# A change to a kernel

A Trainium2 kernel in raw Bass. Each change is traced through the code before it is run; then its result is given, and at the end why.

## The inputs

From the reference program:

~~~python
D_MODEL = 1024
BATCH = 1
SEQ = 128
DEPTH = 2
DEC_BATCH = 1
DEC_SEQ = 512
PAST_LEN = 128
GRID_W = 64
N_MIXERS = 2
N_DA = (DEPTH + 1) // 2
N_MLA = DEPTH // 2
DA_HEADS = 8
DA_HEAD_DIM = 64
DA_V_DIM = 2 * DA_HEAD_DIM
MLA_HEADS = 16
MLA_Q_LORA = 512
MLA_KV_LORA = 256
MLA_NOPE = 64
MLA_ROPE = 32
MLA_QK_DIM = MLA_NOPE + MLA_ROPE
MLA_V_DIM = 64
PEER_HEADS = 8
PEER_N_KEYS = 128
PEER_N_EXPERTS = PEER_N_KEYS * PEER_N_KEYS
PEER_KEY_DIM = 256
PEER_HALF = PEER_KEY_DIM // 2
PEER_TOPK = 16
Q_BLOCK = 128
TOK_BLOCK = 128
ROPE_BASE = 10000.0
EPS = 1e-6
kernel_name = "hybrid_diffattn_mla_peer_prefix_dit_step"
~~~

The reference program's inputs, by name, type and shape:

~~~text
x_prompt: float32 [1, 128, 1024]
x_sample: float32 [1, 512, 1024]
cache_da_k: float32 [1, 1, 128, 16, 64]
cache_da_v: float32 [1, 1, 128, 8, 128]
cache_mla_ckv: float32 [1, 1, 128, 256]
cache_mla_kpe: float32 [1, 1, 128, 32]
c: float32 [1, 1024]
c_ctx: float32 [1024]
norm1: float32 [2, 1024]
norm2: float32 [2, 1024]
ada_w: float32 [2, 1024, 6144]
ada_b: float32 [2, 6144]
da_wq: float32 [1, 1024, 1024]
da_wk: float32 [1, 1024, 1024]
da_wv: float32 [1, 1024, 1024]
da_wo: float32 [1, 1024, 1024]
da_q_norm: float32 [1, 64]
da_k_norm: float32 [1, 64]
da_lq1: float32 [1, 64]
da_lk1: float32 [1, 64]
da_lq2: float32 [1, 64]
da_lk2: float32 [1, 64]
da_subln: float32 [1, 128]
mla_wdq: float32 [1, 1024, 512]
mla_qa_norm: float32 [1, 512]
mla_wuq: float32 [1, 512, 1536]
mla_wdkv: float32 [1, 1024, 288]
mla_kv_norm: float32 [1, 256]
mla_wukv: float32 [1, 256, 2048]
mla_q_norm: float32 [1, 96]
mla_k_norm: float32 [1, 96]
mla_wo: float32 [1, 1024, 1024]
peer_wq: float32 [2, 1024, 2048]
peer_keys: float32 [2, 8, 2, 128, 128]
peer_u: float32 [2, 16384, 1024]
peer_v: float32 [2, 16384, 1024]
~~~

## The kernel

This version passes the check below. Parts that the changes do not touch are left out, as marked.

~~~python
from contextlib import ExitStack
import numpy as np
import concourse.bass as bass
from concourse import mybir
F32 = mybir.dt.float32
F32R = mybir.dt.float32r
U32 = mybir.dt.uint32
F16 = mybir.dt.float16
ALU = mybir.AluOpType
ACT = mybir.ActivationFunctionType
AX = mybir.AxisListType.X
P = 128
# ... lines 13 to 19 left out
HDA, DDA, VDA = 8, 64, 128
HM, DN, DR, DV = 16, 64, 32, 64
# ... lines 22 to 29 left out
TB = T // P
# ... lines 31 to 36 left out
N_FIRST, N_MID, N_LATE = 4, 16, 24
# ... lines 38 to 42 left out
def mixed(nc, cst, inp, outs, g_dram, x_dram):
    es = ExitStack()
    sems = {}
    def sem(name):
        if name not in sems:
            sems[name] = es.enter_context(nc.semaphore(name))
        return sems[name]
# ... lines 50 to 62 left out
    iota = sb(es, "iota", [P, P])
    rsq = sb(es, "rsq", [P, 3, TB, 16])
# ... lines 65 to 68 left out
    ones, ident, rot_da, rot_pe = (consts[:, k, :] for k in range(4))
# ... lines 70 to 96 left out
    def modulation(ring, lam_in, indT, mrow):
        with nc.Block() as block:
            @block.sync
            def _(sp):
# ... lines 101 to 103 left out
                for name, t in (("norms", norms), ("gains", gains), ("lam_in", lam_in),
                                ("consts", consts), ("ada_b", ada_b), ("ind", ind), ("iota", iota),
# ... lines 106 to 157 left out
    def norm(l, half, sq):
        n = f"norm{half}_"
        on_act = (0, 1, 2, 3, 4, 6)
        with nc.Block() as block:
            @block.scalar
            def _(act):
                for k in on_act:
                    act.activation(sq[:, k, :], xT[:, k, :], ACT.Square).then_inc(sem(n + "sq"), 1)
                act.wait_ge(sem(n + "mm"), 1)
                act.activation(small[:, 0:TB], ps[:, 0:TB, 0], ACT.Sqrt, bias=eps[:], scale=1.0 / D).then_inc(sem(n + "sd"), 1)
                for k in range(DC):
                    for c, a, b in SEG:
                        act.wait_ge(sem(n + "v"), 4 + 2 * k + c)
                        act.activation(hT[:, k, a:b], hT[:, k, a:b], ACT.Identity,
                                       bias=mod[:, l, 24 * half + k, c:c + 1])
            @block.tensor
            def _(pe):
                for j in range(4):
                    pe.wait_ge(sem(n + "pair"), j + 1)
                    for tb in range(TB):
                        mm = pe.matmul(ps[:, tb, 0:1], sq[:, 2 * j, tb * P:(tb + 1) * P], ones[:, 0:1],
# ... lines 179 to 181 left out
                for tb in range(TB):
# ... lines 183 to 186 left out
            def _(v):
# ... lines 188 to 195 left out
                v.reciprocal(small[:, 8:8 + TB], small[:, 0:TB]).then_inc(r, 1)
# ... lines 197 to 202 left out
    def diff_qkv(ring, indT, qT, kT, V, rsq, cos, sin, scr, abuf):
# ... lines 204 to 206 left out
        with nc.Block() as block:
# ... lines 208 to 224 left out
            def _(pe):
                def column_sums(m):
                    pe.wait_ge(sem("ad_acc"), 2 * DC * (m + 1))
                    for nb in range(2):
                        for c in range(2):
                            at = 256 + 4 * (m // 2) + 2 * nb + c
                            mm = pe.matmul(ps[:, 1 + 2 * (m % 2), at:at + 1], acc[m % 2][:, c, nb * P:(nb + 1) * P],
                                           ones[:, 0:1], start=True, stop=True)
# ... lines 233 to 250 left out
                def turn_sd():
                    pe.wait_ge(sem("sd_a"), 2)
                    for tb in range(TB):
# ... lines 254 to 285 left out
            def _(act):
# ... lines 287 to 294 left out
                for i in range(16):
                    which, nb = divmod(i, 8)
                    act.wait_ge(sem("qk_mm"), i + 1)
                    act.activation((qT, kT)[which][:, nb, 0:T], bank2(2 * (i % 2)), ACT.Identity,
                                   scale=gains[:, which:which + 1]).then_inc(sem("qk_a"), 1)
                    if i >= 2:
                        act.wait_ge(sem("sq_mm"), i - 1)
                    act.activation(scr[:, 1 + i % 2, :], bank2(2 * (i % 2)), ACT.Square).then_inc(sem("qk_a"), 1)
                    if i >= 1:
                        swap(i - 1)
                    if i == 8:
                        act.wait_ge(sem("sq_mm"), 8)
                        act.activation(sd_q, bank2(4, T, 16), ACT.Sqrt, bias=eps[0:16], scale=1.0 / DDA)\
# ... lines 308 to 311 left out
                act.activation(sd_k, bank2(4, T, 16), ACT.Sqrt, bias=eps[0:16], scale=1.0 / DDA).then_inc(sem("sd_a"), 1)
# ... lines 313 to 323 left out
            def _(v):
# ... lines 325 to 358 left out
                v.reciprocal(rsq[:, 0], ps[:, 5, 256:256 + 16 * TB].rearrange("p (b h) -> p b h", h=16)).then_inc(sem("rs_v"), 1)
# ... lines 360 to 376 left out
    def diff_attention(qT, kT, V, rsq, oT, pr, pT, zall):
        items = [(hd, qb) for hd in range(HDA) for qb in range(TB)]
        def width(qb):
            return T if qb < 4 else TP
        with nc.Block() as block:
# ... lines 382 to 385 left out
            def _(pe):
# ... lines 387 to 408 left out
                def values(w):
# ... lines 410 to 414 left out
                    for k, kb in enumerate(blocks):
# ... lines 416 to 426 left out
            def _(v):
# ... lines 428 to 431 left out
                def at(w, k):
# ... lines 433 to 435 left out
                def maxima(w):
                    hd, qb = items[w]
                    n, z = width(qb), z_(w)
                    for c in range(2):
                        v.wait_ge(sem("da_s"), 2 * w + c + 1)
                        v.tensor_reduce(z[:, c:c + 1], bank2(2 * c, n), AX, ALU.max).then_inc(s, 1)
                        v.wait_ge(s, at(w, 2 * c + 1))
                        v.tensor_scalar(z[:, 2 + c:3 + c], z[:, c:c + 1], rsq[:, 1, qb, 2 * hd + c:2 * hd + c + 1],
                                        None, ALU.mult).then_inc(s, 1)
                def weights(w):
# ... lines 446 to 449 left out
                    v.wait_ge(s, at(w, 5))
                    v.scalar_tensor_tensor(z[:, 8:9], z[:, 7:8], lam[:, 4:5], zall[:, qb, hd:hd + 1], ALU.mult, ALU.mult).then_inc(s, 1)
                    p0, p1 = pr[:, w % 3, 0, 0:n], pr[:, w % 3, 1, 0:n]
                    v.wait_ge(s, at(w, 6))
# ... lines 454 to 460 left out
            def _(act):
                def exps(w):
                    hd, qb = items[w]
                    n = width(qb)
                    z = small[:, 16 * (w % 2):16 * (w % 2) + 16]
                    if w >= 3:
                        act.wait_ge(sem("da_t"), w - 2)
                    for c in range(2):
                        act.wait_ge(sem("da_w"), 2 * c + 2 if w == 0 else 7 * w - 1 + 2 * c)
                        act.activation(pr[:, w % 3, c, 0:n], bank2(2 * c, n), ACT.Exp, bias=z[:, 2 + c:3 + c],
                                       scale=rsq[:, 2, qb, 2 * hd + c:2 * hd + c + 1],
                                       accum_out=z[:, 5:6] if c else zall[:, qb, hd:hd + 1]).then_inc(sem("da_exp"), 1)
# ... lines 473 to 483 left out
                for w in range(len(items) + 3):
                    if w < len(items):
                        exps(w)
# ... lines 487 to 490 left out
    def diff_out(ring, oT, zall, j0, nxt, sq, rinv, hi, lo, wh, wl):
        n = "wo_"
        sums = ps[:, 2, 0:TB * HDA]
        parts = ((0, 0, 320), (0, 320, TS), (1, TS, T))
        with nc.Block() as block:
# ... lines 496 to 501 left out
            def _(pe):
                def spread(h):
                    if h >= 2:
                        pe.wait_ge(sem("sub_v"), h - 1)
                    for tb in range(TB):
                        at = tb * HDA + h
                        mm = pe.matmul(bank2(4 + 2 * (h % 2))[:, tb * P:(tb + 1) * P], rinv[:, at:at + 1].to_broadcast([P, P]),
                                       ident, start=True, stop=True)
                    mm.then_inc(sem("sub_bc"), 1)
                for h in range(HDA):
                    pe.wait_ge(sem("sub_sq"), h + 1)
                    for tb in range(TB):
                        at = tb * HDA + h
                        mm = pe.matmul(sums[:, at:at + 1], sq[:, h % 2, tb * P:(tb + 1) * P], ones[:, 0:1], start=True, stop=True)
# ... lines 516 to 535 left out
            def _(act):
# ... lines 537 to 544 left out
                for h in range(HDA):
                    if h >= 2:
                        act.wait_ge(sem("sub_mm"), h - 1)
                    act.activation(sq[:, h % 2, :], oT[:, h, :], ACT.Square).then_inc(sem("sub_sq"), 1)
# ... lines 549 to 551 left out
                act.activation(rinv[:], rinv[:], ACT.Sqrt, scale=1.0 / VDA).then_inc(sem("sub_sd"), 1)
# ... lines 553 to 654 left out
    def mla_compress(ring, cqT, ckvT, kpeT, kpe_sq, kpe_rot, cq_ms, cos, sin, scr, abuf, acc):
# ... lines 656 to 658 left out
        with nc.Block() as block:
# ... lines 660 to 676 left out
            def _(pe):
                def squares(i):
                    which, nb = parts[i]
                    pe.wait_ge(sem("cmp_a"), evicted[i])
                    product(pe, bank2(4 if which == "q" else 6), ones, scr[:, 1 + i % 2, :], nb == 0,
                            nb == (3 if which == "q" else 1)).then_inc(sem("cmp_sq"), 1)
                def column_sums(m):
                    pe.wait_ge(sem("ad_acc"), 2 * DC * (m + 1))
                    for nb in range(2):
                        for c in range(2):
                            at = 256 + 4 * ((m - N_MID) // 2) + 2 * nb + c
                            mm = pe.matmul(ps[:, 1 + 2 * (m % 2), at:at + 1], acc[:, m % 2, c, nb * P:(nb + 1) * P],
                                           ones[:, 0:1], start=True, stop=True)
                    mm.then_inc(sem("ad_sum"), 1)
                for i, (which, nb) in enumerate(parts):
# ... lines 692 to 715 left out
            def _(act):
                for i, (which, nb) in enumerate(parts):
                    act.wait_ge(sem("cmp_mm"), i + 1)
                    src = bank2(2 * (i % 2))
                    if i == 2:
# ... lines 721 to 723 left out
                        act.activation(kpe_rot[:], kpeT[:], ACT.Identity, scale=gains[0:DR, 11:12]).then_inc(sem("kpe_a"), 1)
                        act.activation(kpe_sq[:], kpeT[:], ACT.Square).then_inc(sem("kpe_a"), 1)
                        act.wait_ge(sem("cmp_sq"), 2)
                        act.activation(scr[:, 3, :], bank2(6), ACT.Sqrt, bias=eps[:], scale=1.0 / KL).then_inc(sem("cmp_sd"), 1)
# ... lines 728 to 730 left out
                    act.activation(dst, src, ACT.Identity, scale=gains[:, g:g + 1]).then_inc(sem("cmp_a"), 1)
                    if i >= 5:
                        act.wait_ge(sem("cmp_sq"), i - 2)
                    elif i in (3, 4):
                        act.wait_ge(sem("cmp_sq"), 2)
                    act.activation(scr[:, 1 + i % 2, :], src, ACT.Square).then_inc(sem("cmp_a"), 1)
                act.wait_ge(sem("cmp_sq"), 6)
                act.activation(cq_ms[:], bank2(4), ACT.Identity, bias=eps[:], scale=1.0 / QL)
# ... lines 739 to 787 left out
    def mla_heads(g, ring, indT, cqT, ckvT, kpe_sq, kpe_rot, cq_ms, qT, kT, V, rsq, cos, sin, scr, xk, qp, turns):
# ... lines 789 to 796 left out
        slot = {step: 2 * (k % 2) for k, step in enumerate(steps)}
        cols = lambda kind: TK if kind == "k" else T
        with nc.Block() as block:
# ... lines 800 to 807 left out
            def _(pe):
# ... lines 809 to 838 left out
                product(pe, bank2(6, TK, 16), ones[0:DR, 0:16], kpe_sq[:], True, False)
                for k, i in enumerate(steps):
                    at = slot[i]
                    if k >= 2:
                        free(k)
                    if not isinstance(i, int):
                        b = int(i[-1])
                        pe.wait_ge(sem(n + "a"), evicted[b])
                        product(pe, bank2(at), rot_pe, qp[:, b, :], True, True).then_inc(sem(n + "rot"), 1)
                        continue
                    kind, b = items[i]
                    if kind == "k":
                        for c in range(2):
                            mm = product(pe, bank2(at, TK), wk[:, c, b * P:(b + 1) * P], ckvT[:, c, :], c == 0, c == 1)
                    else:
                        col = (4 + b if kind == "rope" else b) * P
                        for c in range(4):
                            mm = product(pe, bank2(at), wq[:, c, col:col + P], cqT[:, c, :], c == 0, c == 3)
# ... lines 857 to 871 left out
                for tb in range(TB):
# ... lines 873 to 878 left out
            def _(act):
                act.copy(kT[DN:DQ, :, :], kpe_rot[:].unsqueeze(1).to_broadcast([DR, GH, TK])).then_inc(sem(n + "kpe"), 1)
                for i, (kind, b) in enumerate(items):
                    m, at = cols(kind), slot[i]
                    act.wait_ge(sem(n + "mm"), i + 1)
                    if kind == "rope":
                        act.activation(qp[:, b, :], bank2(at), ACT.Identity, scale=gains[:, 12:13]).then_inc(sem(n + "a"), 1)
                    else:
                        t, col = (qT, 9) if kind == "q" else (kT, 10)
                        for c in range(2):
                            act.activation(t[0:DN, 2 * b + c, 0:m], bank2(at, m)[DN * c:DN * (c + 1)], ACT.Identity,
                                           scale=gains[DN * c:DN * (c + 1), col:col + 1]).then_inc(sem(n + "a"), 1)
                    if i >= 2:
                        act.wait_ge(sem(n + "sq"), i - 1)
                    act.activation(xk[:, i % 2, 0:m], bank2(at, m), ACT.Square).then_inc(sem(n + "a"), 1)
                    if i == 6:
                        act.wait_ge(sem(n + "sq"), 6)
                        act.activation(scr[0:16, 0, :], bank2(6, TK, 16), ACT.Sqrt, bias=eps[0:16], scale=1.0 / DQ)\
                           .then_inc(sem(n + "sd"), 1)
                act.wait_ge(sem(n + "sq"), 11)
                act.activation(scr[0:16, 1, 0:T], bank2(4, T, 16), ACT.Sqrt, scale=1.0 / DQ).then_inc(sem(n + "sd"), 1)
# ... lines 900 to 903 left out
            def _(v):
                w = sem(n + "w")
                for b in range(2):
                    turned, at = turns[:, b, :], slot[f"turn{b}"]
                    v.wait_ge(sem(n + "rot"), b + 1)
                    v.tensor_tensor(turned, bank2(at), sin[:, 0:T], ALU.mult).then_inc(sem(n + "turned"), 1)
# ... lines 910 to 921 left out
                v.reciprocal(rsq[:, 0], ps[:, 4, 0:16 * TB].rearrange("p (b h) -> p b h", h=16)).then_inc(w, 1)
# ... lines 923 to 925 left out
    def mla_attention(g, qT, kT, V, rsq, oT, pr, pT):
        items = [(h, qb) for h in range(GH) for qb in range(TB)]
        n_ = "ma_"
# ... lines 929 to 931 left out
        with nc.Block() as block:
# ... lines 933 to 939 left out
            def _(pe):
# ... lines 941 to 960 left out
                def values(w):
# ... lines 962 to 966 left out
                    for k, kb in enumerate(blocks):
# ... lines 968 to 984 left out
                    v.tensor_reduce(z[:, 0:1], bank2(2 * (w % 2), n), AX, ALU.max).then_inc(s, 1)
                    v.wait_ge(s, 4 * o + (1 if w == 0 else 4 * w - 1))
                    h, qb = items[w]
                    v.tensor_scalar(z[:, 2:3], z[:, 0:1], rsq[:, 1, qb, h:h + 1], None, ALU.mult).then_inc(s, 1)
                def weights(w):
                    n = width(items[w][1])
                    z = small[:, 16 * (w % 2):16 * (w % 2) + 16]
                    v.wait_ge(sem(n_ + "exp"), o + w + 1)
                    v.reciprocal(z[:, 6:7], z[:, 4:5]).then_inc(s, 1)
                    v.wait_ge(s, 4 * (o + w) + 3 + (2 if w + 1 < len(items) else 0))
                    p0 = pr[:, w % 3, 0, 0:n]
                    v.tensor_scalar(p0, p0, z[:, 6:7], None, ALU.mult).then_inc(s, 1)
                maxima(0)
                for w in range(len(items)):
                    if w + 1 < len(items):
                        maxima(w + 1)
                    weights(w)
            @block.scalar
            def _(act):
                def exps(w):
                    h, qb = items[w]
                    n = width(qb)
                    z = small[:, 16 * (w % 2):16 * (w % 2) + 16]
                    if w >= 3:
                        act.wait_ge(sem(n_ + "t"), o + w - 2)
                    act.wait_ge(sem(n_ + "w"), 4 * o + (2 if w == 0 else 4 * w))
                    act.activation(pr[:, w % 3, 0, 0:n], bank2(2 * (w % 2), n), ACT.Exp, bias=z[:, 2:3],
                                   scale=rsq[:, 2, qb, h:h + 1], accum_out=z[:, 4:5]).then_inc(sem(n_ + "exp"), 1)
                def copies(w):
                    h, qb = items[w]
                    n = width(qb)
                    act.wait_ge(sem(n_ + "t"), o + w + 1)
                    if w >= 2:
                        act.wait_ge(sem(n_ + "pv"), o + w - 1)
                    act.copy(pT[:, w % 2, 0:n], bank2(4, n)).then_inc(sem(n_ + "pT"), 1)
                def results(w):
                    h, qb = items[w]
                    act.wait_ge(sem(n_ + "pv"), o + w + 1)
                    r = 64 * (h % 2)
                    act.copy(oT[r:r + 64, (g * GH + h) // 2, qb * P:(qb + 1) * P], ps[r:r + 64, 6 + w % 2, 0:P])\
                       .then_inc(sem(n_ + "o"), 1)
                for w in range(len(items) + 3):
                    if w < len(items):
                        exps(w)
                    if 2 <= w < len(items) + 2:
                        copies(w - 2)
                    if w >= 3:
                        results(w - 3)
    def expert_choice(l, w3, pqT, keysT, selT, rows, gates, steps, sc, s2, cand, c2, vals, idxu, posu, idxp, ranks, posh,
                      shift, fs, first, eq, tabs, sel, mrow):
        n_ = "ch_"
        va, vb = vals[:, 0:HC:2, :], vals[:, 1:HC:2, :]
        AT_IDX, AT_RANKS, AT_SUB = 5 * HC, 5 * HC + 6, 5 * HC + 6 + 5 * HP + 6
        MATS = (4, 9, 14, 19)
        nibbles = steps[:, 2, 0:1]
        one1 = w3[:].rearrange("p (b t n) -> p b t n", b=2, t=16)
        iota_ps = ps[:, 7, 0:P]
        one2 = pqT[:].rearrange("p b i n -> p b i n")
        stage = ring[:, 1:3, 0:GROUPS * BT * NG].rearrange("p b (g t k) -> p b g t k", g=GROUPS, t=BT)
# ... lines 1044 to 1049 stand in the diff
            def _(sp):
                chunk_in(sp, J_PQ[l])
                sp.dma_start(keysT[:], inp["keysT"][l]).then_inc(sem("keys_in"), 16)
                sp.dma_start(steps[:], inp["steps"]).then_inc(sem("keys_in"), 16)
                sp.dma_start(w3[:], inp["wts"][J_PQ[l] + 3]).then_inc(sem(f"chunk_in{J_PQ[l] % SLOTS}"), 16)
                sp.dma_start(x_dram, xT[:]).then_inc(sem("x_away"), 16)
                sp.wait_ge(sem("x_away"), 16 * (l + 1))
                def half_in(h):
                    if h >= 2:
                        sp.wait_ge(sem("late_mm"), h - 1)
                    sp.dma_start(halves[:, h % 2].rearrange("p c n -> p (c n)"), inp["ada_late"][h + l * N_COMPRESS])\
                        .then_inc(sem(f"late_in{h % 2}"), 16)
                for h in early:
                    half_in(h)
                for r in range(STEPS // 2):
                    sp.wait_ge(sem("gm_g"), 2 * (r + 1))
                    dst = g_dram[:, :, r * BT:(r + 1) * BT, :].rearrange("g p t k -> p g (t k)")
                    sp.dma_start(dst, stage[:, r % 2].rearrange("p g t k -> p g (t k)")).then_inc(sem(f"gm_out{r % 2}"), 16)
                    if r == STEPS // 2 - 4:
                        for i in range(2):
                            sp.dma_start(ring[:, 0, i * NE * D:(i + 1) * NE * D], inp["u"][l, i]).then_inc(sem(f"ex_u_in{i}"), 16)
            @block.tensor
            def _(pe):
                def project(tb, c):
                    j, n = J_PQ[l] + c, 4 * tb + c
                    if tb == 0:
                        chunk_in(pe, j)
                    if n >= 3:
                        pe.wait_ge(sem(n_ + "qa"), n - 2)
                    w = (w3[:] if c == 3 else ring[:, j % SLOTS, :]).rearrange("p (c n) -> p c n", c=DC)
                    for q in range(4):
                        for dc in range(DC):
                            mm = pe.matmul(ps[:, 5 + n % 3, q * P:(q + 1) * P], w[:, dc, q * P:(q + 1) * P],
                                           hT[:, dc, tb * P:(tb + 1) * P], start=dc == 0, stop=dc == DC - 1)
                        if q == 1 and n:
                            scores((n - 1) // 4, (n - 1) % 4)
                    mm.then_inc(sem(n_ + "qm"), 1)
                def scores(tb, c):
                    n = 4 * tb + c
                    if n == 0:
                        pe.wait_ge(sem("keys_in"), 32 * (l + 1))
                    pe.wait_ge(sem(n_ + "qa"), n + 1)
                    if tb:
                        pe.wait_ge(sem(n_ + "sc"), n - 3)
                    for i in range(4 * c, 4 * c + 4):
                        mm = pe.matmul(ps[:, c, (i % 4) * P:(i % 4 + 1) * P], pqT[:, tb % 2, i, :],
                                       keysT[:, i, :], start=True, stop=True)
                    mm.then_inc(sem(n_ + "s"), 1)
                def turn_sel(tb):
                    pe.wait_ge(sem(n_ + "sel"), tb + 1)
                    pe.wait_ge(sem(n_ + "f"), 3 * (tb + 1))
                    if tb:
                        pe.wait_ge(sem(n_ + "selT"), tb)
                    for k in range(3):
                        src = (sel[:, tb, 0], sel[:, tb, 1], fs[:, tb])[k].rearrange("p h k -> p (h k)")
                        mm = pe.transpose(ps[:, 5, k * P:(k + 1) * P], src, ident)
                    mm.then_inc(sem(n_ + "t"), 1)
                def late_turn(h):
                    at = h - early[0]
                    pe.wait_ge(sem("late_row"), h + 1)
                    mod_turn(pe, ps[:, 4, 384 + 4 * at:388 + 4 * at], mrow[:, h % 2, :]).then_inc(sem("late_t"), 1)
                def late_half(h):
                    if h != early[0]:
                        late_turn(h - 1)
# ... lines 1114 to 1125 stand in the diff
                    mm.then_inc(sem("gm_mm"), 1)
# ... lines 1127 to 1141 stand in the diff
                def query(n):
                    tb, c = divmod(n, 4)
                    act.wait_ge(sem(n_ + "qm"), n + 1)
                    act.copy(pqT[:, tb % 2, 4 * c:4 * c + 4, :].rearrange("p c n -> p (c n)"),
                             ps[:, 5 + n % 3, :]).then_inc(sem(n_ + "qa"), 1)
                def score(n):
                    tb, c = divmod(n, 4)
                    act.wait_ge(sem(n_ + "s"), n + 1)
                    if tb >= 2 and c == 0:
                        act.wait_ge(sem(n_ + "v"), (tb - 2) * AT_SUB + AT_IDX)
                    act.copy(sc[:, tb % 2, 4 * c:4 * c + 4, :].rearrange("p c n -> p (c n)"), ps[:, c, :])\
                       .then_inc(sem(n_ + "sc"), 1)
                def tables(tb):
                    act.wait_ge(sem(n_ + "v"), tb * AT_SUB + AT_RANKS)
                    for k, src in enumerate((ranks[:], idxp[:, 1:HC:2, 1:17])):
                        act.copy(tabs[:, k], src.unsqueeze(3).to_broadcast([P, HP, 16, 16])).then_inc(sem(n_ + "tab"), 1)
                def late_row(h):
                    act.wait_ge(sem("late_mm"), h + 1)
                    if h >= 2:
                        act.wait_ge(sem("late_t"), h - 1)
                    act.copy(mrow[:, h % 2, :], ps[0:2, 4, 0:256]).then_inc(sem("late_row"), 1)
                def exps(tb):
                    act.wait_ge(sem(n_ + "v"), (tb + 1) * AT_SUB)
                    act.activation(fs[:, tb], fs[:, tb], ACT.Exp).then_inc(sem(n_ + "exp"), 1)
                def evict_sel(tb):
# ... lines 1167 to 1180 stand in the diff
                    src = ps[:, b:b + 3, :].rearrange("p b (t n) -> p (b t) n", t=4)\
                        .rearrange("p t (g k) -> p t g k", k=NG)
                    dst = stage[:, q, :, (r % 2) * SUB:(r % 2 + 1) * SUB, :].rearrange("p g t k -> p t g k")
                    act.copy(dst, src).then_inc(sem("gm_g"), 1)
                for n in range(4 * TB + 1):
                    if n:
# ... lines 1187 to 1213 stand in the diff
                for r in range(STEPS):
                    t0 = r * SUB
# ... lines 1216 to 1222 stand in the diff
            @block.vector
            def _(v):
                s = sem(n_ + "v")
                def done(k):
                    v.wait_ge(s, k)
                    v.memset(small[:, 61:62], 0.0)
                def finish(tb):
                    f = sem(n_ + "f")
                    v.wait_ge(sem(n_ + "exp"), tb + 1)
                    v.tensor_reduce(small[:, HP:2 * HP], fs[:, tb], AX, ALU.add).then_inc(f, 1)
                    v.wait_ge(f, 3 * tb + 1)
                    v.reciprocal(small[:, 2 * HP:3 * HP], small[:, HP:2 * HP]).then_inc(f, 1)
                    v.wait_ge(f, 3 * tb + 2)
                    out = fs[:, tb] if tb < 3 else gates[:, (tb - 3) * P:(tb - 2) * P].rearrange("p (h k) -> p h k", h=HP)
                    v.tensor_tensor(out, fs[:, tb], small[:, 2 * HP:3 * HP].unsqueeze(2).to_broadcast([P, HP, 16]), ALU.mult)\
                     .then_inc(f, 1)
                def lookups(tb):
                    d, k = sem(n_ + "d"), 6 * tb
                    over = lambda a: a.unsqueeze(2).to_broadcast([P, HP, 16, 16])
                    table = lambda t: t.unsqueeze(1).to_broadcast([P, HP, 16, 16])
                    v.wait_ge(sem(n_ + "tab"), 2 * (tb + 1))
                    v.tensor_tensor(eq[:, 0], over(posh[:, 0]), table(first[:, 0]), ALU.is_ge).then_inc(d, 1)
                    v.tensor_tensor(eq[:, 1], over(posh[:, 1]), table(first[:, 1]), ALU.is_equal).then_inc(d, 1)
                    v.wait_ge(d, k + 2)
                    v.tensor_tensor(eq4[:], eq4[:], tab4[:], ALU.mult).then_inc(d, 1)
                    for e, n in enumerate((128, 64, 32)):
                        v.wait_ge(d, k + 3 + e)
                        v.tensor_tensor(eq4[:, :, :, 0:n], eq4[:, :, :, 0:n], eq4[:, :, :, n:2 * n], ALU.add).then_inc(d, 1)
                    v.wait_ge(d, k + 6)
                    v.tensor_tensor(sel[:, tb], eq4[:, :, :, 0:16], eq4[:, :, :, 16:32], ALU.add)\
                     .then_inc(sem(n_ + "sel"), 1)
                    if tb >= 3:
                        v.wait_ge(sem(n_ + "sel"), tb + 1)
                        v.scalar_tensor_tensor(rows[:, (tb - 3) * P:(tb - 2) * P], sel[:, tb, 0].rearrange("p h k -> p (h k)"),
                                               float(NK), sel[:, tb, 1].rearrange("p h k -> p (h k)"), ALU.mult, ALU.add)
                def choose(tb):
                    q, k = tb % 2, tb * AT_SUB
                    for c in range(4):
                        lists = range(4 * c, 4 * c + 4)
                        v.wait_ge(sem(n_ + "sc"), 4 * tb + c + 1)
                        v.memset(small[:, 50 + c:51 + c], 0.0)
                        for i in lists:
                            v.max(vals[:, i, 0:8], sc[:, q, i, :]).then_inc(s, 1)
                        k += 4
                        done(k)
                        for i in lists:
                            v.match_replace(s2[:, i, :], vals[:, i, 0:8], sc[:, q, i, :], NEG).then_inc(s, 1)
                        for i in lists:
                            v.max_index(idxu[:, i, 0:8], vals[:, i, 0:8], sc[:, q, i, :]).then_inc(s, 1)
                        k += 4
                        done(k)
                        for i in lists:
                            v.max(vals[:, i, 8:16], s2[:, i, :]).then_inc(s, 1)
                        k += 8
                        done(k)
                        for i in lists:
                            v.max_index(idxu[:, i, 8:16], vals[:, i, 8:16], s2[:, i, :]).then_inc(s, 1)
                        k += 4
# ... lines 1281 to 1284 left out
                    for at, i0, n, m in ((0, 0, 1, 16), (16, 1, 3, 8), (40, 4, 4, 4), (56, 8, 8, 1)):
                        a = va[:, :, i0:i0 + n].unsqueeze(3).to_broadcast([P, HP, n, m])
                        b = vb[:, :, 0:m].unsqueeze(2).to_broadcast([P, HP, n, m])
                        v.tensor_tensor(cand[:, :, at:at + n * m].rearrange("p h (i j) -> p h i j", i=n), a, b, ALU.add)\
# ... lines 1289 to 1297 left out
                    for h in range(HP):
                        v.match_replace(c2[:, h, :], fs[:, tb, h, 0:8], cand[:, h, :], NEG).then_inc(s, 1)
                    k += HP
                    done(k)
                    for h in range(HP):
                        v.max(fs[:, tb, h, 8:16], c2[:, h, :]).then_inc(s, 1)
                        v.max_index(posu[:, h, 0:8], fs[:, tb, h, 0:8], cand[:, h, :]).then_inc(s, 1)
                    k += 2 * HP
                    done(k)
                    for h in range(HP):
                        v.max_index(posu[:, h, 8:16], fs[:, tb, h, 8:16], c2[:, h, :]).then_inc(s, 1)
                    k += HP
                    done(k)
                    v.tensor_scalar(shift[:, 0], posu[:], 3, 2, ALU.logical_shift_right, ALU.logical_shift_left).then_inc(s, 1)
                    v.tensor_copy(posh[:, 0], posu[:]).then_inc(s, 1)
                    v.tensor_copy(small[:, 0:HP], fs[:, tb, :, 0]).then_inc(s, 1)
                    k += 3
                    done(k)
                    v.tensor_tensor(shift[:, 1], nibbles.bitcast(U32).unsqueeze(2).to_broadcast([P, HP, 16]), shift[:, 0],
                                    ALU.logical_shift_right).then_inc(s, 1)
                    v.tensor_tensor(fs[:, tb], fs[:, tb], small[:, 0:HP].unsqueeze(2).to_broadcast([P, HP, 16]), ALU.subtract)\
                     .then_inc(s, 1)
                    k += 2
                    done(k)
                    v.scalar_tensor_tensor(shift[:, 0], shift[:, 1], 15, posu[:], ALU.bitwise_and, ALU.bitwise_and)\
                     .then_inc(s, 1)
                    k += 1
                    assert k == (tb + 1) * AT_SUB
                    done(k)
                    v.tensor_copy(posh[:, 1], shift[:, 0]).then_inc(sem(n_ + "off"), 1)
                    v.wait_ge(sem(n_ + "off"), tb + 1)
                    lookups(tb)
                def gate_step(r):
                    t0 = r * SUB
                    v.wait_ge(sem("gm_iota"), 1)
                    v.wait_ge(sem(n_ + "selT"), (t0 + SUB - 1) // P + 1)
                    if r >= 2:
                        v.wait_ge(sem("gm_mm"), r - 1)
                    n = SCALED
                    v.tensor_tensor(one2[:, r % 2, DIRECT:DIRECT + n],
                                    selT[:, 1, t0 + DIRECT:t0 + DIRECT + n].unsqueeze(2).to_broadcast([P, n, P]),
                                    iota_ps.unsqueeze(1).to_broadcast([P, n, P]), ALU.is_equal).then_inc(sem("gm_eq"), 1)
                    for t in range(DIRECT):
                        v.tensor_scalar(one2[:, r % 2, t, :], iota_ps, selT[:, 1, t0 + t:t0 + t + 1],
                                        selT[:, 2, t0 + t:t0 + t + 1], ALU.is_equal, ALU.mult)
                    v.tensor_tensor(one1[:, r % 2, 0:SUB], selT[:, 0, t0:t0 + SUB].unsqueeze(2).to_broadcast([P, SUB, P]),
                                    iota_ps.unsqueeze(1).to_broadcast([P, SUB, P]), ALU.is_equal)\
                     .then_inc(sem("gm_one"), 1)
                eq4, tab4 = (t[:].rearrange("p a h s k -> p a h (s k)") for t in (eq, tabs))
                v.memset(idxp[:, :, 0:1], 0.0)
                v.wait_ge(sem("keys_in"), 32 * (l + 1))
                v.tensor_copy(first[:], steps[:, 0:2, :].rearrange("p a (s k) -> p a s k", s=16)).then_inc(sem(n_ + "off0"), 1)
                v.wait_ge(sem(n_ + "off0"), 1)
                for tb in range(TB):
                    choose(tb)
                finish(TB - 1)
                k0 = 2 * (early[0] + l * N_COMPRESS)
                v.wait_ge(sem("late_t"), early[-1] + 1)
                add_bias(v, 1, k0, k0 + 2 * len(early), ps[:, 4, 384:384 + 4 * len(early)]).then_inc(sem("mod_v"), 1)
# ... lines 1357 to 1363 stand in the diff
        N = P // NE
        NI = 2 * P
        flat = hT[:].rearrange("p k n -> p (k n)")
        Yg = [flat[:, k * D:(k + 1) * D] for k in range(2)]
        Yb = [flat[:, k * D:(k + 1) * D] for k in range(2, 4)]
        free = xT[:].rearrange("p k n -> p (k n)")
        slots = [free[:, 0:2 * D], free[:, 2 * D:4 * D]] + [gbuf[:, k, :] for k in range(GSLOTS - 2)]
        Gc = [x[:, 4 * D:4 * D + NE * TD].rearrange("p (k t) -> p k t", k=NE) for x in (free, flat)]
        Wf = ring[:, 2, 2 * TD * NG:2 * TD * NG + NE * TD].rearrange("p (k t) -> p k t", k=NE)
        Yd = [x[:, :, :].rearrange("p k n -> p (k n)")[:, 0:D] for x in (rawu, rawv)] + [ring[:, 2, 0:D]]
        def up_bank(k):
            return ps[:, 6 + k, 0:TD]
        with nc.Block() as block:
            @block.sync
            def _(sp):
                for q in range(2):
                    sp.wait_ge(sem(f"gm_out{q}"), 16 * 8)
                for i in range(N):
                    s = i % 2
                    if i >= 2:
                        sp.wait_ge(sem(n_ + "ul"), NE * (i - 1))
                        sp.dma_start(rawu[:, s, :], inp["u"][l, i]).then_inc(sem(n_ + f"u_in{s}"), 16)
                    if i % 2 == 0:
                        g = i // 2
                        if g >= 2:
                            sp.wait_ge(sem(n_ + "gc"), 2 * (g - 1))
                        sp.dma_start(Gt[:, g % 2, :, :].rearrange("p t k -> p (t k)"),
                                     g_dram[g].rearrange("p t k -> p (t k)")).then_inc(sem(n_ + f"g_in{g % 2}"), 16)
                    if i >= 2:
                        sp.wait_ge(sem(n_ + "vl"), NE * (i - 1))
                    sp.dma_start(rawv[:, s, :], inp["v"][l, i]).then_inc(sem(n_ + f"v_in{s}"), 16)
                sp.wait_ge(sem(n_ + "acc"), NI - 2)
                sp.wait_ge(sem(n_ + "wg"), NE * (N - 1))
                sp.dma_start(xT[:], x_dram).then_inc(sem("x_back"), 16)
                if l == 1:
                    for j in range(4):
                        sp.wait_ge(sem(n_ + "x"), 4 * (j + 1))
                        sp.dma_start(outs["y"][:, 2 * j:2 * j + 2], xT[:, 2 * j:2 * j + 2]).then_inc(sem("stored"), 16)
            @block.gpsimd
            def _(pool):
                for m in range(NI):
                    b, j = divmod(m, P)
                    if m >= GSLOTS:
                        pool.wait_ge(sem(n_ + "acc"), m - GSLOTS + 1)
                    c = b * P + j
                    pool.indirect_dma_start(out=slots[m % GSLOTS], out_offset=None, in_=inp[f"uv{l}"],
                                            in_offset=bass.IndirectOffsetOnAxis(ap=rows[:, c:c + 1], axis=0))\
                        .then_inc(sem(f"row_in{m % GSLOTS}"), 16)
            @block.tensor
            def _(pe):
                def up(i):
                    for k in range(NE):
                        pe.wait_ge(sem(n_ + "ul"), NE * i + k + 1)
                        if i >= 1:
                            pe.wait_ge(sem(n_ + "gelu"), NE * (i - 1) + k + 1)
                        for dc in range(DC):
                            if i + k == 0:
                                pe.wait_ge(sem(n_ + "hl"), dc + 1)
                            for x, y in ((0, 0), (0, 1), (1, 0)):
# ... lines 1423 to 1607 left out
    def expert_layer(l):
        with ExitStack() as st:
# ... lines 1610 to 1612 left out
            with ExitStack() as s2:
                expert_choice(l, sb(s2, f"w3{l}", [P, 4096]), sb(s2, f"pqT{l}", [P, 2, HC, P]), sb(s2, f"keysT{l}", [P, HC, NK]),
                              sb(s2, f"selT{l}", [P, 3, TD]), rows, gates, sb(s2, f"steps{l}", [P, 3, 256]), sb(s2, f"sc{l}", [P, 2, HC, NK]),
# ... lines 1616 to 1619 left out
                              sb(s2, f"shift{l}", [P, 2, HP, 16], U32), sb(s2, f"fs{l}", [P, TB, HP, 16]),
                              sb(s2, f"first{l}", [P, 2, 16, 16], F16), sb(s2, f"eq{l}", [P, 2, HP, 16, 16], F16),
                              sb(s2, f"tabs{l}", [P, 2, HP, 16, 16], F16), sb(s2, f"sel{l}", [P, TB, 2, HP, 16]), sb(s2, f"mrow{l}", [2, 2, 256]))
# ... lines 1623 to 1629 left out
    with es:
        with ExitStack() as st:
            indT = sb(st, "indT_da", [16, 2, 8, P])
            zall = sb(st, "zall", [P, TB, HDA])
# ... lines 1634 to 1645 left out
            with ExitStack() as s2:
                diff_out(ring, hT, zall, J_WO0, range(J_PQ[0], J_PQ[0] + 3), sb(s2, "sq_o", [P, 2, T]), sb(s2, "rinv", [P, TB * HDA]),
# ... lines 1648 to 1691 left out
def rope_tables():
# ... lines 1693 to 1696 left out
    for rows, width, first, d in ((64, T, 0, 64), (DR, TK, 0, DR)):
        cos, sin = np.ones((rows, width), f), np.zeros((rows, width), f)
# ... lines 1699 to 1723 left out
def kernel(**inputs):
# ... lines 1725 to 1773 left out
    sent = {
# ... lines 1775 to 1781 left out
        "consts": np.stack([np.ones((P, P), f), np.eye(P, dtype=f), both, rot_pe], 1),
# ... lines 1783 to 1786 left out
        "iota": np.broadcast_to(np.arange(P, dtype=f)[None], (P, P)),
# ... lines 1788 to 1816 left out
~~~

## The check

Each version is built for the chip and then run in the instruction-level simulator with its race detector on. The run must end, and the outputs must be finite and agree with the reference within bounds. A version can fail by a data race, a semaphore race, a deadlock, NaN or inf, wrong values, a read of memory that it has not written, or a refusal by the build. The simulator fills memory that was never written with NaN and refuses most reads of bytes that still belong to an earlier tile.

## Change 1, to the kernel above

~~~diff
--- before.py
+++ after.py
@@ -1044,6 +1044,10 @@
         SUB, DIRECT, SCALED = 12, 2, 6
         STEPS = TD // SUB
         early = (range(0, N_CHOICE), range(N_CHOICE, N_LATE - N_COMPRESS))[l]
+        GROUPS_AHEAD = ((early[0:5], early[5:10]), (early[0:2], early[2:4], (), ()))[l]
+        BEHIND = (early[10:12], ())[l]
+        AHEAD = len(GROUPS_AHEAD) + 1
+        gate_bank = lambda r: 0 if r < AHEAD else 3 * ((r - AHEAD + 1) % 2)
         halves = xT[:].rearrange("p k n -> p (k n)")[:, 0:4096].rearrange("p (s c n) -> p s c n", s=2, c=DC)
         with nc.Block() as block:
             @block.sync
@@ -1114,12 +1118,14 @@
                     pe.wait_ge(sem(f"late_in{h % 2}"), 16 * (h // 2 + 1))
                     mod_rows(pe, ps[0:2, 4, 0:256], halves[:, h % 2]).then_inc(sem("late_mm"), 1)
                 def gate_step(r):
-                    b = 3 * (r % 2)
-                    pe.wait_ge(sem("gm_one"), r + 1)
+                    b = gate_bank(r)
                     pe.wait_ge(sem("gm_pool"), r + 1)
                     pe.wait_ge(sem("gm_scaled"), r + 1)
-                    if r >= 2:
+                    if r >= AHEAD:
+                        pe.wait_ge(sem("gm_one"), r - AHEAD + 1)
                         pe.wait_ge(sem("gm_g"), r - 1)
+                    elif r:
+                        pe.wait_ge(sem("gm_g"), r)
                     for t in range(SUB):
                         mm = pe.matmul(ps[:, b + t // 4, (t % 4) * P:(t % 4 + 1) * P], one1[:, r % 2, t, :],
                                        one2[:, r % 2, t, :], start=True, stop=True)
@@ -1127,15 +1133,22 @@
                 for n in range(4 * TB):
                     project(n // 4, n % 4)
                 scores(TB - 1, 3)
-                for h in early:
+                pe.wait_ge(sem(n_ + "sc"), 4 * TB)
+                turn_sel(0)
+                for r, group in enumerate(GROUPS_AHEAD):
+                    for h in group:
+                        late_half(h)
+                    gate_step(r)
+                    if r == 0:
+                        turn_sel(1)
+                        turn_sel(2)
+                for h in BEHIND:
                     late_half(h)
                 late_turn(early[-1])
-                for tb in range(3):
-                    turn_sel(tb)
+                gate_step(AHEAD - 1)
                 pe.wait_ge(sem("mod_v"), 14 + 4 * l)
-                pe.wait_ge(sem(n_ + "sc"), 4 * TB)
                 pe.wait_ge(sem(n_ + "selT"), 3)
-                for r in range(STEPS):
+                for r in range(AHEAD, STEPS):
                     gate_step(r)
             @block.scalar
             def _(act):
@@ -1167,14 +1180,25 @@
                     act.wait_ge(sem(n_ + "t"), tb + 1)
                     act.copy(selT[:, :, tb * P:(tb + 1) * P], ps[:, 5, 0:3 * P].rearrange("p (k t) -> p k t", k=3))\
                        .then_inc(sem(n_ + "selT"), 1)
+                def one_hots(r):
+                    act.wait_ge(sem(n_ + "selT"), 1)
+                    if r >= 2:
+                        act.wait_ge(sem("gm_mm"), r - 1)
+                    for t in range(SUB):
+                        at = act.activation(one1[:, r % 2, t, :], iota[:], ACT.Square,
+                                            bias=selT[:, 0, r * SUB + t:r * SUB + t + 1], scale=-1.0)
+                    at.then_inc(sem("gm_far"), 1)
+                    act.wait_ge(sem("gm_far"), r + 1)
+                    act.activation(one1[:, r % 2, 0:SUB, :], one1[:, r % 2, 0:SUB, :], ACT.Relu,
+                                   bias=ones[:, 0:1], scale=-1.0).then_inc(sem("gm_scaled"), 1)
                 def scaled(r):
-                    act.wait_ge(sem("gm_eq"), r + 1)
+                    act.wait_ge(sem("gm_eq"), r - AHEAD + 1)
                     for t in range(DIRECT, DIRECT + SCALED):
                         at = act.activation(one2[:, r % 2, t, :], one2[:, r % 2, t, :], ACT.Identity,
                                             scale=selT[:, 2, r * SUB + t:r * SUB + t + 1])
                     at.then_inc(sem("gm_scaled"), 1)
                 def evict_g(r):
-                    b, q = 3 * (r % 2), (r // 2) % 2
+                    b, q = gate_bank(r), (r // 2) % 2
                     act.wait_ge(sem("gm_mm"), r + 1)
                     if r % 2 == 0 and r >= 4:
                         act.wait_ge(sem(f"gm_out{q}"), 16 * (r // 4))
@@ -1187,27 +1211,31 @@
                         score(n - 1)
                     if n < 4 * TB:
                         query(n)
-                    if n == 4 * TB:
-                        for h in early[0:4]:
-                            late_row(h)
-                    if n % 4 == 0 and n >= 8:
+                    if n % 4 == 0 and 8 <= n < 4 * TB:
                         exps(n // 4 - 2)
                     if n in MATS:
                         tables(MATS.index(n))
-                for h in early[4:11]:
-                    late_row(h)
-                tables(TB - 1)
-                for h in early[11:]:
-                    late_row(h)
                 act.copy(iota_ps, iota[:]).then_inc(sem("gm_iota"), 1)
                 evict_sel(0)
-                evict_sel(1)
+                for r, group in enumerate(GROUPS_AHEAD):
+                    one_hots(r)
+                    for h in group:
+                        late_row(h)
+                    evict_g(r)
+                    if r == 0:
+                        evict_sel(1)
+                        exps(TB - 2)
+                        evict_sel(2)
+                tables(TB - 1)
+                for h in BEHIND:
+                    late_row(h)
+                one_hots(AHEAD - 1)
                 exps(TB - 1)
-                evict_sel(2)
-                for r in range(STEPS + 1):
+                evict_g(AHEAD - 1)
+                for r in range(AHEAD, STEPS + 1):
                     if r < STEPS:
                         scaled(r)
-                    if r:
+                    if r > AHEAD:
                         evict_g(r - 1)
             @block.gpsimd
             def _(pool):
@@ -1216,7 +1244,7 @@
                     pool.wait_ge(sem(n_ + "selT"), (t0 + SUB - 1) // P + 1)
                     if r >= 2:
                         pool.wait_ge(sem("gm_mm"), r - 1)
-                    for t in range(DIRECT + SCALED, SUB):
+                    for t in range(0 if r < AHEAD else DIRECT + SCALED, SUB):
                         last = pool.tensor_scalar(one2[:, r % 2, t, :], iota[:], selT[:, 1, t0 + t:t0 + t + 1],
                                                   selT[:, 2, t0 + t:t0 + t + 1], ALU.is_equal, ALU.mult)
                     last.then_inc(sem("gm_pool"), 1)
@@ -1357,7 +1385,7 @@
                 if l == 0:
                     v.wait_ge(sem("mod_v"), 13)
                     scale_norm(v, 1, 0).then_inc(sem("mod_v"), 1)
-                for r in range(STEPS):
+                for r in range(AHEAD, STEPS):
                     gate_step(r)
     def experts(l, rows, gates, hs, ht, Us, Vs, Gt, rawu, rawv, Ws, gbuf, act4):
         n_ = "ex_"
~~~

### Trace

1. The hunks in order.
 - Constants: `GROUPS_AHEAD`, `BEHIND`, `AHEAD` (3 for l=0, 5 for l=1) and `gate_bank`.
 - PE `gate_step`: bank from `gate_bank`; `gm_one` counted from AHEAD; new `gm_g` waits.
 - PE order: the `sc` wait and `turn_sel(0)` move up, gate steps interleave with `late_half`, and the final loop starts at AHEAD.
 - ACT: new `one_hots` (writes `one1`, new semaphore `gm_far`); `scaled` rebased; `evict_g` uses `gate_bank`; the main order is rewritten.
 - Pool: fills all 12 of `one2` for r < AHEAD.
 - DVE: gate loop starts at AHEAD.

2. Sizes. `rows` uses tb−3 and `turn_sel` runs for three blocks. TD=384 fits: STEPS = 384/12 = 32, agreeing with `sp.wait_ge(sem(f"gm_out{q}"), 16 * 8)`, eight stores per parity. `MATS` and the `tb < 3` split fit TB=5. The old `early[11:]` and the new `early[10:12]` fit twelve halves for l=0. N_COMPRESS and N_CHOICE are left out; for l=1 `early[2:4]` fits four halves, 12 to 15.

3. PSUM banks of the gate steps. For l=0, r=0,1,2 use banks 0–2, r=3 uses 3–5, r=4 uses 0–2, and r=31 uses 3*((31−3+1)%2)=3. For l=1, r=0..4 use 0–2 and r=5 uses 3–5.
 Is a bank rewritten before its eviction? For 0<r<AHEAD the wait is `gm_g >= r`, so step r−1 is out. At r=AHEAD+1 the previous user is AHEAD−1, whose eviction makes `gm_g` equal AHEAD, exactly r−1. Later r shares with r−2, and `gm_g >= r-1` covers it.
 Banks 0–3 held scores; `pe.wait_ge(sem(n_ + "sc"), 4 * TB)` precedes step 0. Banks 4 and 5 are first taken at r=AHEAD, after `mod_v` 14+4l and `selT` 3.

4. Bank 5 for `turn_sel(0)`. Project n=18 wrote bank 5, and `scores(TB-1, 3)` waits `qa >= 20`, so it is evicted. `turn_sel(1)` and `turn_sel(2)` wait for `selT` 1 and 2. Bank 7 held n=17; ACT's own `query(17)` read it after `qm`, before `act.copy(iota_ps, ...)`. No PE access to bank 7 remains in the block.

5. Bank 4 under interleaving. `late_half(h)` first runs `late_turn(h-1)`, which waits `late_row >= h`, so ACT has finished reading the row before PE writes bank 4 again. Gate steps between halves touch only 0–2. DVE reads columns 384 and up only after `late_t >= early[-1]+1`, and PE re-enters bank 4 only after `mod_v`.

6. `one_hots` writes `one1`, which is a view of `w3`, the fourth projection chunk. Can PE still be reading those weights? ACT passed `evict_sel(0)`, waiting `t >= 1`, incremented by a transpose issued after all projections. The Trainium skill's TensorE page states that MATMULs start and complete in program order, so `w3` is free.
 Likewise Pool writes `one2`, a view of `pqT`, after `selT >= 1`, which follows the same transpose and thus all score matmuls. `stage` overlays ring slots 1 and 2; its first write waits `gm_mm >= 1`, again after the projections.

7. Values of `one_hots`. Square gives (sel0 − iota)². Relu with scale −1 and bias `ones[:, 0:1]` gives max(0, 1−d²): 1 at d=0, 0 at any integer |d|≥1. The selections are sums of integer table entries, so this equals `is_equal`. Each bias is a [P,1] SBUF operand, legal for ScalarE per the skill's ScalarE page. `ones` and `iota` were loaded in the modulation block.
 The in-place Relu waits `gm_far >= r+1`, put on the last of twelve Squares; ScalarE is strict FIFO per the PSUM page, so that last completion covers the earlier ones. The bias read of `selT` waits `selT >= 1`. Token columns reach at most 59, inside block 0.

8. `one2` for r<AHEAD comes wholly from Pool: t=0..11 with `is_equal` then `mult` by `selT[:, 2]`, all SBUF. `gm_pool >= r+1` orders PE after it. At r=AHEAD DVE and ACT take over t=0..7 of slot r%2; DVE waits `gm_mm >= r-1`, which follows step AHEAD−2 and hence Pool's fill of that slot. ACT's `scaled` follows `gm_eq`.

9. Semaphore counts. `gm_scaled`: `one_hots(r)` then `scaled(r)`, one each, so r+1 holds throughout. `gm_one` and `gm_eq` first rise at r=AHEAD, so r−AHEAD+1 is right: 1 at first, 29 at r=31 for l=0. `gm_far` is new and waits r+1 without an l term, as the other `gm_` counts do. Their reset between layers is in lines left out; whether it covers the new name cannot be read here.

10. Deadlock, l=0. ACT runs `evict_sel(0)`, `one_hots(0)`, rows 0–4, `evict_g(0)`, `evict_sel(1)`, `exps(3)`, `evict_sel(2)`. PE runs `turn_sel(0)`, halves 0–4, step 0, turns 1 and 2.
 Does delaying `exps(3)` cross-block DVE? `finish(4)` alone follows the choose loop, so earlier finishes lie inside it, presumably one block behind, in left-out lines. Then `finish(3)` stalls in `choose(4)`; what ACT needs before `exps(3)` is `sel` 2 and `f` 6, supplied by `finish(1)` and `lookups(1)`. `turn_sel(2)` needs `f` 9, from `finish(2)`, whose `exps(2)` stays at n=16. No cycle appears.
 `tables(4)` then follows `exps(3)` and needs DVE's ranks of block 4, reachable. `exps(4)` waits 5*AT_SUB, set before `lookups(4)` waits for the tables. `finish(4)`, `late_t` 12 and `mod_v` follow. PE's step 2 needs `one_hots(2)`, whose `gm_mm >= 1` is met.

11. Deadlock, l=1. `evict_g(4)` runs ahead of the main loop and waits `gm_out0 >= 16`. SP stores only after every `half_in`; `half_in(15)` waits `late_mm >= 14`, met in the group `early[2:4]`. Then SP stores at `gm_g >= 2`, which `evict_g(1)` has reached, so the wait ends. `late_row(15)` waits `late_t >= 14`, given by `late_turn(13)` inside `late_half(14)`.

12. The tail. ACT's last loop does `scaled(AHEAD)` without an eviction, since AHEAD−1 was evicted before; r=32 evicts step 31. All 32 evictions occur once, and SP's sixteen waits, up to 32, are met.

13. Weighing. The riskiest new access is ACT's early overwrite of `w3` through `one1`, closed by `act.wait_ge(sem(n_ + "t"), tb + 1)` in `evict_sel(0)`. Bank reuse is closed by `pe.wait_ge(sem("gm_g"), r)`. The only residue is the unseen reset of `gm_far` and the unseen place of `finish`. The expectation is a pass.

Verdict before the run: it passes the check (chance of passing: 83 in 100).

### Result

The version passed the check. It also gave the right result on a Trainium2 chip.

## Why change 1 passed

A near version failed with a data race:

~~~text
RaceCondition: Single-core race (core 0)
READ(selT0) without proper synchronization with prior op WRITE(selT0) which is Activation instruction #398, but this READ is only synchronized with Activation instructions through #396.
Prior Instruction I-5819 : ACT TensorCopy wait:S[ch_t]>=1 out=[dt.float32@selT0_set:[[1152, 128], [384, 3], [1, 128]]] in=[dt.float32@ps_set+2560:[[4096, 128], [1, 384]]]  update:S[ch_selT]++1
Current Instruction I-5820 : ACT Activation out=[dt.float32@w30_set:[[4096, 128], [1, 128]]] in=[dt.float32@iota_set:[[128, 128], [1, 128]], dt.float32@selT0_set:[[1152, 128], [1, 1]], -1, 0] func=ActivationFunctionType.Square 
~~~

From that version to this one:

~~~diff
--- before.py
+++ after.py
@@ -1182,4 +1182,5 @@
                        .then_inc(sem(n_ + "selT"), 1)
                 def one_hots(r):
+                    act.wait_ge(sem(n_ + "selT"), 1)
                     if r >= 2:
                         act.wait_ge(sem("gm_mm"), r - 1)
~~~

The easiest place to break is ACT following itself. `evict_sel(0)` ends in an `act.copy` into `selT`, and `one_hots(0)` comes next, its Square taking `bias=selT[:, 0, ...]`. Being on one queue does not make the written bytes visible to the next instruction. `act.wait_ge(sem(n_ + "selT"), 1)` does: that copy is the increment to 1. One is enough, because steps below AHEAD read columns 0 to 59 at most, all in block 0.

The near version lacks only this line. Its message pairs I-5819, the copy that updates `ch_selT`, with I-5820, the Square that reads `selT0`, and says the read is synchronized with Activation instructions only through #396, while the write is #398. So the deciding rule comes from the message: an ACT read of an ACT write needs a wait or an explicit drain between them. The Trainium skill's VectorE page agrees, reporting a ScalarE accumulator output read stale as the next op's `scale` operand on trn2 without a semaphore.

In the kernel before the change, ACT's read of `selT` sat in `scaled`, behind `gm_eq`, which DVE raises only after its own `selT` wait. `one_hots(0)` has no such detour. The passing version ran correctly on a chip; the near version on a chip is not run.

The trace in hindsight. Step 7 decided it: "The bias read of `selT` waits `selT >= 1`", with columns up to 59, is the protection whose removal fails. Step 13 instead ranked the `w3` overwrite as riskiest.

Step 11 is false in "met in the group `early[2:4]`". On that step's own numbering, `half_in(15)` waits `late_mm >= 14`, which `late_half(13)` supplies, and 13 is `early[1]`, in the group `early[0:2]`. The conclusion of no cycle stands.

Steps 9 and 10 left the reset of `gm_far` and the place of `finish` open, on left-out lines; the pass shows that neither fails this check. Step 11's numbering 12 to 15 also rests on left-out constants.

To carry over. When ACT gains an instruction whose bias or scale operand was written by the ACT copy just before it, check for a wait that covers that copy (on its own semaphore, or on one that another engine raises only after waiting for it, as `gm_eq` was) or an explicit drain, and check that a wait's count covers the columns read.
